# A change to a kernel

A Trainium2 kernel in Tile. Each change is traced through the code before it is run; then its result is given, and at the end why.

## The inputs

From the reference program:

~~~python
D_MODEL = 1024
BATCH = 1
SEQ = 256
DEPTH = 1
CHUNK = 64
N_META = 16
ATT_HEADS = 8
HEAD_DIM = 64
ATT_WIDTH = ATT_HEADS * HEAD_DIM
Q_BLOCK = 128
SSM_WIDTH = D_MODEL // 2
SSM_GROUP = 16
SSM_GROUPS = SSM_WIDTH // SSM_GROUP
SSM_STATE = 64
N_EXPERTS = 32
TOP_K = 4
D_EXPERT = D_MODEL
SWIGLU_LIMIT = 7.0
SWIGLU_ALPHA = 1.702
LN_EPS = 1e-5
DEEPNORM_ALPHA = (2.0 * DEPTH) ** 0.25
DEEPNORM_BETA = (8.0 * DEPTH) ** -0.25
Q_OFF = 0
K_OFF = Q_OFF + ATT_WIDTH
V_OFF = K_OFF + ATT_WIDTH
F_OFF = V_OFF + ATT_WIDTH
U_OFF = F_OFF + ATT_HEADS
GA_OFF = U_OFF + SSM_WIDTH
GB_OFF = GA_OFF + D_MODEL
IN_COLS = GB_OFF + D_MODEL
kernel_name = "hybrid_fox_s5_moe_deepnorm"
~~~

## The kernel

This version passes the check below. Parts that the changes do not touch are left out, as marked.

~~~python
import math
from contextlib import ExitStack
import concourse.bass as bass
import concourse.tile as tile
from concourse import mybir
from concourse.masks import make_identity
from concourse._compat import with_exitstack
F32 = mybir.dt.float32
F32R = mybir.dt.float32r
BF16 = mybir.dt.bfloat16
I32 = mybir.dt.int32
U32 = mybir.dt.uint32
AF = mybir.ActivationFunctionType
ALU = mybir.AluOpType
AX = mybir.AxisListType
PSUM = bass.MemoryType.PSUM
ENG = mybir.EngineType
P = 128
D = 1024
KD = D // P
SEQ = 256
NMETA = 16
T = SEQ + NMETA
NH = 8
DH = 64
NG = 32
NC_ = 16
# ... lines 28 to 34 stand in the diff
M0 = NMETA // 2
TOPK = 4
CAP = 64
EPS = 1e-5
ALPHA = 2.0 ** 0.25
MAGIC = 12582912.0
NEG = -3.0e38
V_OFF, F_OFF, U_OFF, GA_OFF, GB_OFF, IN_COLS = 1024, 1536, 1544, 2056, 3080, 4104
@with_exitstack
def hybrid_trunk_kernel(ctx: ExitStack, tc: tile.TileContext, x, meta, ln_in_g, ln_in_b, w_in, b_f,
                        w_up_a, w_up_b, w_o, a_re, a_im, log_dt, b_re, b_im, c_re, c_im, ssm_d,
                        w_glu, b_glu, ln1_g, ln1_b, w_router, b_router, w_gate, b_gate, w_up, b_up,
                        w_down, b_down, ln2_g, ln2_b, out):
    nc = tc.nc
    V, S, G, TE = nc.vector, nc.scalar, nc.gpsimd, nc.tensor
    def bc(ap, axis, n):
        a = ap.unsqueeze(axis)
        shape = list(a.shape)
        shape[axis] = n
        return a.broadcast_to(shape)
    x2 = x.rearrange("b t d -> (b t) d")
    out2 = out.rearrange("b t d -> (b t) d")
    const = ctx.enter_context(tc.tile_pool(name="const", bufs=1))
    keep = ctx.enter_context(tc.tile_pool(name="keep", bufs=1))
    wA = ctx.enter_context(tc.tile_pool(name="wA", bufs=NWA))
    front, scan, att = ExitStack(), ExitStack(), ExitStack()
    ps = front.enter_context(tc.tile_pool(name="ps", bufs=6, space=PSUM))
    fk = ctx.enter_context(tc.tile_pool(name="fk", bufs=1, side="right"))
    sp = scan.enter_context(tc.tile_pool(name="sp", bufs=1, side="right"))
    psb = scan.enter_context(tc.tile_pool(name="psb", bufs=1, space=PSUM))
    ap_ = att.enter_context(tc.tile_pool(name="ap", bufs=1, side="right"))
    order = ExitStack()
    order.enter_context(tc.manual_schedule(engines={ENG.PE, ENG.SP}))
    def pst(cols, dt=F32, rows=P):
        t = ps.tile([P, 512], F32, name="ps", tag="ps")
        return t[:rows, :cols]
    xall = ap_.tile([P, 2, D], F32, name="xall", tag="pr1")
    xt = [xall[:, i] for i in range(2)]
    mt = ap_.tile([P, D], F32, name="mt", tag="pr0")
    ident = const.tile([P, P], F32, name="ident")
    make_identity(nc, ident)
    R_ARE, R_AIM, R_L1G, R_L1B, R_L2G, R_L2B, NROW = 16, 32, 48, 56, 64, 72, 80
    R_BGLU, R_D, R_BF, NROW2 = 0, 4, 8, 9
    prow0 = sp.tile([P, P], F32, name="prow0", tag="y", bufs=1)
# ... lines 79 to 93 stand in the diff
        nc.sync.dma_start(xt[0][:, n * 512:(n + 1) * 512], x2[0:P, n * 512:(n + 1) * 512])
    nc.sync.dma_start(mt[:NMETA], meta)
# ... lines 96 to 101 stand in the diff
    nc.sync.dma_start(prow[R_L1G:R_L1G + 8], ln1_g.rearrange("l (k p) -> (l k) p", p=P))
# ... lines 103 to 134 stand in the diff
    qA = keep.tile([P, NH, SEQ], F32, name="qA", tag="gate0")
    kA = keep.tile([P, NH, T], F32, name="kA", tag="gate1")
    wrg = keep.tile([P, KD, NE], F32, name="wrg")
    rsum = keep.tile([P, 2 * NE], F32, name="rsum")
    iot = const.tile([P, CAP], F32, name="iot")
    ioe = const.tile([P, NE], F32, name="ioe")
    tri = const.tile([P, P], BF16, name="tri")
    onesb = const.tile([P, P], BF16, name="onesb")
    def rsqrt_steps(y, hv):
        r = hv.shape[0]
        ti = const.tile([P, 1], I32, name="nti", tag="nti", bufs=3)[:r]
        t = const.tile([P, 1], F32, name="nt", tag="nt", bufs=3)[:r]
        yield V.tensor_single_scalar(ti, hv.bitcast(I32), 1, ALU.logical_shift_right)
        yield V.tensor_scalar(y.bitcast(I32), ti, -1.0, float(0x5F3759DF - (1 << 22) - (1 << 31)),
                              op0=ALU.mult, op1=ALU.add)
        for _ in range(3):
            yield V.scalar_tensor_tensor(t, y, hv, y, op0=ALU.mult, op1=ALU.mult)
            yield V.scalar_tensor_tensor(y, t, -1.5, y, op0=ALU.add, op1=ALU.mult)
    def norm_steps(halves_, res, eps=EPS):
        r = halves_[0].shape[0]
        rs, nm, mv = (t_[:r] for t_ in res)
        st = const.tile([P, 2, 6], F32, name="st", tag="st", bufs=3)[:r]
        va = const.tile([P, 1], F32, name="va", tag="va", bufs=3)[:r]
        for c, h_ in enumerate(halves_):
            yield V.bn_stats(st[:, c], h_)
        yield V.bn_aggr(mv, st)
        yield V.tensor_scalar(va, mv[:, 1:2], eps, 0.5, op0=ALU.add, op1=ALU.mult)
        yield from rsqrt_steps(rs, va)
        yield V.scalar_tensor_tensor(nm, mv[:, 0:1], -1.0, rs, op0=ALU.mult, op1=ALU.mult)
    def norm_tiles():
        return [const.tile([P, n], F32, name=t_, tag=t_, bufs=5) for t_, n in (("rs", 1), ("nm", 1), ("mv", 2))]
    def steps(n, *gens):
        gens = list(gens)
        while gens and n != 0:
            n -= 1
            gens = [g for g in gens if next(g, None) is not None]
# ... lines 171 to 213 stand in the diff
        return S.copy(uT[:, j], project(wu, j, 0, T))
    res = [norm_tiles() for _ in range(3)]
    gens = [norm_steps([t_[:, 0:512], t_[:, 512:]], r_) for t_, r_ in zip(xt, res)]
    sq = sp.tile([NMETA, D], F32, name="sq", tag="E", bufs=2)
    with tc.manual_schedule(engines={ENG.DVE, ENG.Activation, ENG.Pool}):
        for t_ in (wfp, bz, Mz, qA, kA):
            G.memset(t_, 0.0)
        G.tensor_scalar(prow[0:16].rearrange("j (g p) -> j g p", g=2), bc(ldt, 2, NS), 1.0, 1.0,
                        op0=ALU.mult, op1=ALU.mult)
        pp = pst(16)
        TE.transpose(pp, prow0[:16], ident[:16, :16])
        S.copy(pcol0, pp)
        rs_m, nm_m, sm = (t_[:NMETA] for t_ in res[2])
        va_m = const.tile([P, 1], F32, name="va", tag="va", bufs=3)[:NMETA]
        S.activation(sq, mt[:NMETA], AF.Identity, accum_out=sm[:, 0:1])
        steps(4, gens[0])
        V.tensor_scalar_mul(nm_m, sm[:, 0:1], -1.0 / D)
        S.activation(sq, mt[:NMETA], AF.Square, bias=nm_m, accum_out=sm[:, 1:2])
        steps(4, gens[1], gens[0])
        steps(4, gens[0], gens[1])
        V.tensor_scalar(va_m, sm[:, 1:2], 0.5 / D, 0.5 * EPS, op0=ALU.mult, op1=ALU.add)
        g = rsqrt_steps(rs_m, va_m)
# ... lines 236 to 269 stand in the diff
    S.copy(pcol2[:, :NROW2], pp)
    with tc.issue_after(xn.ins):
        mark = u_tile(1)
    with tc.issue_after(mark.ins):
        for i in range(4):
            G.tensor_scalar(wfp[:, :, 32 * i:32 * i + NH], wf, 1.0, 1.0, op0=ALU.mult, op1=ALU.mult)
        G.memset(ones, 1.0)
        G.tensor_scalar(identb, ident, 1.0, 1.0, op0=ALU.mult, op1=ALU.mult)
        G.memset(cmask, 0.0)
        G.affine_select(out=cmask, in_=cmask, compare_op=ALU.is_ge, fill=NEG, base=0,
                        pattern=[[-1, P]], channel_multiplier=1)
        G.iota(iot, pattern=[[1, CAP]], base=1, channel_multiplier=0, allow_small_or_imprecise_dtypes=True)
        G.iota(ioe, pattern=[[1, NE]], base=0, channel_multiplier=0, allow_small_or_imprecise_dtypes=True)
        G.memset(tri, 1.0)
        G.affine_select(out=tri, in_=tri, compare_op=ALU.is_gt, fill=0.0, base=0,
                        pattern=[[1, P]], channel_multiplier=-1)
        G.memset(onesb, 1.0)
    def pt16(name):
        return sp.tile([P, NPAIR], F32, name=name)
    def texp(dst, src, tag):
        a, n, b = (pt16(f"{tag}{i}") for i in range(3))
        ni = sp.tile([P, NPAIR], I32, name=f"{tag}i")
        V.tensor_scalar(a, src, 88.0, -88.0, op0=ALU.min, op1=ALU.max)
# ... lines 293 to 303 left out
        V.tensor_mul(dst, b, ni.bitcast(F32))
    dt_, mag, th = pt16("dt"), pt16("mag"), pt16("th")
    texp(dt_, col(0, 16), "xa")
    V.tensor_mul(mag, col(R_ARE, 16), dt_)
# ... lines 308 to 333 left out
        V.scalar_tensor_tensor(sn, sn, c, h2, op0=ALU.add, op1=ALU.mult)
    V.scalar_tensor_tensor(sn, sn, 1.0, hw, op0=ALU.add, op1=ALU.mult)
    V.tensor_scalar_mul(cs, h2, -1.0 / f(14))
    for c in (1.0 / f(12), -1.0 / f(10), 1.0 / f(8), -1.0 / f(6), 1.0 / f(4), -1.0 / f(2)):
        V.scalar_tensor_tensor(cs, cs, c, h2, op0=ALU.add, op1=ALU.mult)
# ... lines 339 to 345 left out
    are, aim = col(R_ARE, 16), col(R_AIM, 16)
# ... lines 347 to 383 left out
        pt = pst(512)
# ... lines 385 to 419 left out
    def scan_b(u):
# ... lines 421 to 431 left out
        if h == 0:
            Ms[q] = pst(P)
        pt = pst(512)
        for i in range(2):
            for jj in range(2):
                c, c0 = (2 * i + jj) * P, 32 - 32 * jj
                TE.transpose(pt[:, c:c + P], bz[:, i, jj, c0:c0 + P], ident)
        S.copy(bT.rearrange("p a b n -> p (a b n)"), pt)
        for i in range(2):
            for jj in range(2):
                r, j = slice(64 * h + 32 * jj, 64 * h + 32 * jj + 32), j0 + jj
                TE.matmul(Ms[q][r, r], bz[:, i, jj, 96:128], cT[i][:, 32 * j:32 * j + 32], start=i == 0, stop=i == 1,
                          skip_group_check=True)
        if h == 1:
            for r in (slice(32 * j, 32 * j + 32) for j in range(4)):
                S.copy(Mz[r, q % 2, r], Ms[q][r, r])
            Ms[q] = Mz[:, q % 2]
        W = sp.tile([P, 2, 2, CH], F32, name="W", tag="p1", bufs=3)
        Ws[u] = W, bT, ux
    def scan_u(u):
# ... lines 452 to 457 left out
        ec, es = (bc(E[:, i, 2 * h:2 * h + 2], 2, 2) for i in range(2))
        src = pb[:, :, :2 * CH].rearrange("p j (r n) -> p j r n", r=2)
        p2 = sp.tile([P, 2, 2, CH], F32, name="p2", tag="p2", bufs=3)
        V.tensor_mul(W, src, ec)
        V.tensor_mul(p2, src, es)
        G.tensor_add(W[:, :, 0], W[:, :, 0], p2[:, :, 1])
        G.tensor_sub(W[:, :, 1], W[:, :, 1], p2[:, :, 0])
        for jj in range(2):
            mg = mag2[:, 2 * u + jj:2 * u + jj + 1].broadcast_to([P, CH])
            for i in range(2):
                V.tensor_tensor_scan(W[:, jj, i], mg, W[:, jj, i], 0.0, ALU.mult, ALU.add)
        p2 = sp.tile([P, 2, 2, CH], F32, name="p2", tag="p2", bufs=3)
        V.tensor_mul(p2, W, es)
        V.tensor_mul(W, W, ec)
# ... lines 472 to 479 stand in the diff
            pys[q] = pst(SEQ)
        py = pys[q]
        W = Ws[u][0]
        for o in range(2):
            for i in range(2):
                for jj in range(2):
                    j, r = 2 * u + jj, 64 * h + 32 * jj
                    c_ = cT[i][:, 32 * j:32 * j + 32] if o else cL[i][:, j]
                    TE.matmul(py[r:r + 32, o * P:(o + 1) * P], c_, W[:, jj, i, M0 - 1 + o:M0 - 1 + o + P],
                              start=o == 0 and i == 0, stop=o == 1 and i == 1, skip_group_check=True)
        if h == 1:
            TE.matmul(py[:, :P], Ms[q], uT[:, q, NMETA::2], start=False, stop=True, skip_group_check=True)
            y = sp.tile([P, T], F32, name="y", tag="y", bufs=1)[:, :SEQ]
            ya = sp.tile([P, T], F32, name="ya", tag="ya", bufs=1)[:, :SEQ]
            V.scalar_tensor_tensor(y.rearrange("p (m o) -> p o m", o=2),
                                   uT[:, q, NMETA:].rearrange("p (m o) -> p o m", o=2), col2(R_D + q),
                                   py.rearrange("p (o m) -> p o m", o=2), op0=ALU.mult, op1=ALU.add)
            S.activation(ya, y, AF.Square)
            V.tensor_scalar(ya, ya, 0.044715, 1.0, op0=ALU.mult, op1=ALU.add)
# ... lines 499 to 520 stand in the diff
    V.tensor_scalar_add(fx, pt, col2(R_BF))
    V.scalar_tensor_tensor(fa, fx, -1.0, fx, op0=ALU.mult, op1=ALU.min)
    S.activation(fa, fa, AF.Exp)
    S.activation(fa, fa, AF.Ln, bias=1.0)
    V.scalar_tensor_tensor(fx, fx, 0.0, fa, op0=ALU.min, op1=ALU.subtract)
    V.tensor_tensor_scan(Ft, ones, fx, 0.0, ALU.mult, ALU.add)
    for par, (ba, b2) in enumerate(((64, 96), (0, 32))):
        with tc.issue_after(amark.ins):
            S.copy(kA[b2:b2 + NH, par::2], bc(ident[b2:b2 + NH, b2 + par:b2 + NH:2], 2, T))
            S.copy(qA[ba:ba + NH, par::2], bc(ident[ba:ba + NH, ba + par:ba + NH:2], 2, SEQ))
        S.mul(kA[ba:ba + NH, par::2], bc(Ft[ba:ba + NH], 1, 4), -1.0)
        S.copy(qA[b2:b2 + NH, par::2], bc(Ft[b2:b2 + NH, NMETA:], 1, 4))
    def k_tile(j):
        pt = project(wk, j, 0, T)
        S.copy(kA[0:64, 2 * j], pt[0:64])
        S.copy(kA[64:128, 2 * j + 1], pt[64:128])
    def q_tile(j):
        pt = project(wq, j, NMETA, T)
        S.mul(qA[0:64, 2 * j], pt[0:64], 0.125)
        S.mul(qA[64:128, 2 * j + 1], pt[64:128], 0.125)
    vT = ap_.tile([P, 4, T], F32, name="vT")
    def v_tile(j):
        S.copy(vT[:, j], project(wv, j, 0, T))
    k_tile(0)
# ... lines 545 to 550 stand in the diff
    scan_b(0)
    scan_u(0)
    scan_b(1)
    tables(1)
# ... lines 555 to 560 left out
    wg = [wslice(GA_OFF)]
    pr = [ap_.tile([P, NH, NMETA + (i + 1) * P], F32, name=f"pr{i}", tag=f"pr{i}") for i in range(2)]
    def scores(h):
        for i in range(2):
            n = NMETA + (i + 1) * P
            sc = pst(n)
            TE.matmul(sc, qA[:, h, i * P:(i + 1) * P], kA[:, h, :n], start=True, stop=False)
            TE.matmul(sc[:, n - P:], identb, cmask, start=False, stop=True)
            sm = ap_.tile([P, 3], F32, name="sm", tag="sm", bufs=4)
            V.reduce_max(sm[:, 0:1], sc, AX.X, negate=True)
            S.activation(pr[i][:, h], sc, AF.Exp, bias=sm[:, 0:1], accum_out=sm[:, 1:2])
            V.reciprocal(sm[:, 2:3], sm[:, 1:2])
            S.mul(pr[i][:, h], pr[i][:, h], sm[:, 2:3])
# ... lines 574 to 595 left out
    wg.append(wslice(GA_OFF + 512))
    vmz = ap_.tile([P, 4, P], F32, name="vmz", tag="vmz")
    G.memset(vmz, 0.0)
    for j in range(4):
        for g in range(2):
            h = 2 * j + g
            S.copy(vmz[g * 64:g * 64 + 64, j, 16 * h:16 * h + 16], vT[g * 64:g * 64 + 64, j, 0:NMETA])
    vm = ap_.tile([P, 512], F32, name="vm")
    vn = ap_.tile([P, 2, 512], F32, name="vn", tag="vn")
    for dst, src in ((vm, lambda j: vmz[:, j]), (vn[:, 0], lambda j: vT[:, j, 16:144]),
                     (vn[:, 1], lambda j: vT[:, j, 144:272])):
        pt = pst(512)
        for j in range(4):
            TE.transpose(pt[:, j * P:(j + 1) * P], src(j), ident)
        S.copy(dst, pt)
    scan_u(5)
    scan_b(6)
    pm = ap_.tile([P, SEQ], F32, name="pm")
    pt = pst(SEQ)
    for i in range(2):
        pmc = ap_.tile([P, NH, NMETA], F32, name="pmc", tag="pmc", bufs=2)
# ... lines 617 to 624 stand in the diff
        for g in range(2):
            h = 2 * j + g
            pt = pst(384)
            TE.transpose(pt[:, 0:P], pr[0][:, h, 16:144], ident)
            TE.transpose(pt[:, P:2 * P], pr[1][:, h, 16:144], ident)
            TE.transpose(pt[:, 2 * P:3 * P], pr[1][:, h, 144:272], ident)
            pT = ap_.tile([P, 384], F32, name="pT", tag="pT", bufs=4)
            S.copy(pT, pt)
            pTs.append(pT)
        TE.matmul(pa, vm[:, j * P:(j + 1) * P], pm, start=True, stop=False, skip_group_check=True)
        for g in range(2):
            h = 2 * j + g
            TE.matmul(pa[g * 64:g * 64 + 64], vn[:, 0, h * 64:h * 64 + 64], pTs[g][:, 0:256],
                      start=False, stop=False, skip_group_check=True)
        for g in range(2):
# ... lines 640 to 649 stand in the diff
    scan_b(7)
    values(3)
    att.close()
    moe = ExitStack()
    wC = moe.enter_context(tc.tile_pool(name="wC", bufs=NWC, reuse_waits="tile"))
    pools = {"wA": wA, "wC": wC, "fk": fk, "keep": keep}
# ... lines 656 to 663 stand in the diff
    def expert_load(w, e, qtr, load=True):
# ... lines 665 to 672 stand in the diff
            nc.sync.dma_start(t_, w[0, e, qtr * 256:qtr * 256 + 256].rearrange("(k p) n -> p k n", p=P))
        return t_
    def prefetch(n):
        seq = [(w, e, qtr) for e in range(2) for w in (w_gate, w_up) for qtr in range(4)]
        seq += [(w_down, e, qtr) for qtr in range(4) for e in range(2)]
        for _ in range(n):
            w, e, qtr = seq[nload[0]]
            ready[(w.tensor.name, e, qtr)] = expert_load(w, e, qtr)
    prefetch(2)
    gate = [keep.tile([P, KD, SEQ], F32, name=f"gate{i}", tag=f"gate{i}") for i in range(2)]
    def gate_tile(i, hf_, j):
        S.activation(gate[i][:, 4 * hf_ + j], project(wg[2 * i + hf_], j, NMETA, T), AF.Tanh, scale=0.5)
# ... lines 685 to 690 left out
    wua = slab(w_up_a[0], 4)
    gate_tile(0, 1, 0)
    gate_tile(0, 1, 1)
    scan_out(6)
    gate_tile(0, 1, 2)
# ... lines 696 to 711 stand in the diff
    scan_out(7)
    up_a(2)
    up_a(3)
    wg.append(wslice(GB_OFF + 512))
# ... lines 716 to 719 left out
    wB = moe.enter_context(tc.tile_pool(name="wB", bufs=NWB, reuse_waits="tile"))
    pools["wB"] = wB
    wo = []
    for i in range(4):
        t_ = wB.tile([P, 2048], F32, name="w", tag="w").rearrange("p (k n) -> p k n", n=D)
        nc.sync.dma_start(t_, w_o[0, 256 * i:256 * i + 256].rearrange("(k p) n -> p k n", p=P))
        wo.append(t_)
# ... lines 727 to 734 left out
    wg_ = slab(w_glu[0], 4)
    for j in range(4):
        gate_tile(1, 1, j)
    prefetch(NWB - 4)
# ... lines 739 to 773 stand in the diff
    posm = keep.tile([P, 2, NE], F32, name="posm")
    over = keep.tile([P, 2, NE], F32, name="over")
    norms = [None, None]
    def raw(i):
        with tc.high_priority(offset=HP):
            rs, nm, mv = res_ = norm_tiles()
            g = norm_steps(po[i], res_, EPS / ALPHA ** 2)
            for n in range(2):
                steps(1, g)
                S.copy(z1[:, i, n * 512:n * 512 + 512], po[i][n])
            steps(-1, g)
            nb = mk.tile([P, NE], F32, name="nb", tag="nb")
            V.scalar_tensor_tensor(nb, rsum[:, :NE], nm, rsum[:, NE:], op0=ALU.mult, op1=ALU.add)
        norms[i] = rs, nm, nb
    def normed(i):
        rs, nm, _ = norms[i]
        S.activation(z1[:, i, :512], z1[:, i, :512], AF.Identity, scale=rs, bias=nm)
        V.tensor_scalar(z1[:, i, 512:], z1[:, i, 512:], rs, nm, op0=ALU.mult, op1=ALU.add)
    z1T = [None, None]
    xy = keep.tile([P, 2, KD, P], F32, name="xy", tag="gate0")
    XT = xy[:, 0]
    Ysb = xy[:, 1].rearrange("p k n -> p (k n)")
    def affine(k, out_, in_):
        if k % 2:
            V.tensor_scalar(out_, in_, col(R_L1G + k), col(R_L1B + k), op0=ALU.mult, op1=ALU.add)
        else:
            S.activation(out_, in_, AF.Identity, scale=col(R_L1G + k), bias=col(R_L1B + k))
    def transposed(i):
        z1T[i] = xy[:, 1] if i else fk.tile([P, KD, P], F32, name="z1T", tag="y2T")
        for k4 in range(2):
            pt = pst(512)
            for k in range(4):
                TE.transpose(pt[:, k * P:(k + 1) * P], z1[:, i, (4 * k4 + k) * P:(4 * k4 + k + 1) * P], ident)
            S.copy(z1T[i][:, 4 * k4:4 * k4 + 4].rearrange("p k n -> p (k n)"), pt)
    def route(i):
        pl = pst(NE)
        for k in range(KD):
            TE.matmul(pl, z1T[i][:, k], wrg[:, k], start=k == 0, stop=k == KD - 1)
# ... lines 812 to 817 left out
        with tc.high_priority(offset=HP):
# ... lines 819 to 822 left out
            V.tensor_tensor(oh, bc(ioe, 1, TOPK), bc(f8[:, :TOPK], 2, NE), ALU.is_equal)
            with nc.allow_low_precision(reason="sums of zeros and ones"):
                V.tensor_reduce(maskb[:, i], oh.rearrange("p j e -> p e j"), AX.X, ALU.add)
        return m8, oh
    def positions(i):
        pq = pst(NE)
# ... lines 829 to 832 left out
    def weigh(i, m8, oh):
        wt = mk.tile([P, 8], F32, name="wt", tag="wt")
        V.tensor_scalar_mul(wt[:, 4:5], m8[:, 0:1], -1.0)
        S.activation(wt[:, 0:4], m8[:, 0:4], AF.Exp, bias=wt[:, 4:5], accum_out=wt[:, 5:6])
        V.reciprocal(wt[:, 6:7], wt[:, 5:6])
        V.tensor_scalar_mul(wt[:, 0:4], wt[:, 0:4], wt[:, 6:7])
# ... lines 839 to 853 stand in the diff
            TE.matmul(pts[k // 4][:, (k % 4) * P:(k % 4 + 1) * P], z1[:, i, k * P:(k + 1) * P],
                      sel[:, i].rearrange("p e s -> p (e s)"), start=i == 0 and k % 4 == 0, stop=i == 1,
                      skip_group_check=True)
    def select(sel, p, i0, i1):
        V.tensor_tensor(sel[:, i0:i1], iot.unsqueeze(1).unsqueeze(1).broadcast_to([P, i1 - i0, 2, CAP]),
                        bc(posm[:, i0:i1, 2 * p:2 * p + 2], 3, CAP), ALU.is_equal)
    sel0 = mk.tile([P, 2, 2, CAP], F32, name="sel0", tag="sel0", bufs=1)
# ... lines 861 to 870 stand in the diff
        elif k == 3:
            r0 = route(0)
        elif k == 5:
            positions(0)
# ... lines 875 to 881 stand in the diff
    r1 = route(1)
    positions(1)
    select(sel0, 0, 1, 2)
    gather_mm(pts0, sel0, 1)
    for k in range(KD):
# ... lines 887 to 889 left out
    pq = pst(NE)
    for i in range(2):
        TE.matmul(pq, onesb, maskb[:, i], start=i == 0, stop=i == 1)
    cnt = keep.tile([P, NE + 1], F32, name="cnt")
    cnti = keep.tile([P, NE + 1], I32, name="cnti")
    V.tensor_copy(cnt[:, 0:NE], pq)
    V.reduce_max(cnt[:, NE:NE + 1], cnt[:, 0:NE], AX.X)
    V.tensor_copy(cnti, cnt)
    front.close()
    mp = moe.enter_context(tc.tile_pool(name="mp", bufs=1, side="right", reuse_waits="tile"))
    pg = moe.enter_context(tc.tile_pool(name="pg", bufs=2, space=PSUM, reuse_waits="tile"))
    py_ = moe.enter_context(tc.tile_pool(name="py", bufs=1, space=PSUM, reuse_waits="tile"))
    px = moe.enter_context(tc.tile_pool(name="px", bufs=2, space=PSUM, reuse_waits="tile"))
    ups = fk.tile([P, 2, 512], F32, name="ups", tag="y2T")
    acc = keep.tile([P, 2, D], F32, name="acc", tag="acc")
    def broadcast(r, n):
        pt = px.tile([P, 512], F32, name="px", tag="px")
        for k in range(4):
            TE.matmul(pt[:, k * P:(k + 1) * P], col(r + 4 * n + k).broadcast_to([P, P]), ident,
                      start=k == 0, stop=k == 3, skip_group_check=True)
        return pt
    def residual():
        for n in range(2):
            ns = slice(n * 512, n * 512 + 512)
            pg_, pb_ = broadcast(R_L1G, n), broadcast(R_L1B, n)
            for i in range(2):
                a = acc[:, i, ns]
                V.scalar_tensor_tensor(a, z1[:, i, ns], ALPHA, pg_, op0=ALU.mult, op1=ALU.mult)
                V.scalar_tensor_tensor(a, pb_, ALPHA, a, op0=ALU.mult, op1=ALU.add)
    def weights(p, sel):
        V.tensor_mul(sel, sel, bc(comb[:, :, 2 * p:2 * p + 2], 3, CAP))
        pt = px.tile([P, 512], F32, name="px", tag="px")
# ... lines 922 to 957 left out
    def activate(e, pgt, put):
        up = ups[:, e % 2]
        V.tensor_scalar_min(pgt, pgt, 7.0)
        S.activation(up, pgt, AF.Sigmoid, scale=1.702)
        V.tensor_mul(up, up, pgt)
        V.tensor_scalar(put, put, 7.0, -7.0, op0=ALU.min, op1=ALU.max)
        V.scalar_tensor_tensor(up, put, 1.0, up, op0=ALU.add, op1=ALU.mult)
        return up
    def act_T(up):
        pt = px.tile([P, 512], F32, name="px", tag="px")
        for j in range(4):
            TE.transpose(pt[:, j * P:(j + 1) * P], up[:, j * P:(j + 1) * P], ident)
        aT = mp.tile([P, 4, 2, CAP], F32, name="aT", tag="aT", bufs=2)
# ... lines 971 to 974 left out
        for qtr in range(4):
# ... lines 976 to 993 left out
    def down_bias(i):
        pt = px.tile([P, 512], F32, name="px", tag="px")
# ... lines 996 to 999 left out
        for n in range(2):
            pt = px.tile([P, 512], F32, name="px", tag="px")
            ns = slice(n * 512, n * 512 + 512)
            TE.matmul(pt, cbT[bs], bias[bs, ns], start=True, stop=True)
            V.tensor_add(acc[:, i, ns], acc[:, i, ns], pt)
    gb2 = []
    def norm_rows():
        gb2.append(keep.tile([P, 2, D], F32, name="gb2", tag="gate1"))
        for j, r in enumerate((R_L2G, R_L2B)):
            for n in range(2):
                S.copy(gb2[0][:, j, n * 512:n * 512 + 512], broadcast(r, n))
# ... lines 1011 to 1030 left out
    for qtr in range(3):
        for g in range(2):
            e = NE - 2 + g
            ready[w_down.tensor.name, e, qtr] = expert_load(w_down, e, qtr)
    lasts = [expert_load(w_down, NE - 2 + g, 3, load=False) for g in range(2)]
    for k in range(2):
        for g in range(2):
            part_load(lasts[g], w_down, NE - 2 + g, 3, k)
            ready[w_down.tensor.name, NE - 2 + g, 3] = lasts[g]
    order.close()
    anyc = nc.values_load(cnti[0:1, NE:NE + 1], min_val=0, max_val=SEQ)
    with tc.If(anyc > CAP):
        def slot(pool):
            return pool.tile([P, 2048], F32, name="w", tag="w")
        h1Td = slot(wB).rearrange("p (k t) -> p k t", k=KD)
        for k in range(KD):
            pt = px.tile([P, 512], F32, name="px", tag="px")
            for i in range(2):
                TE.transpose(pt[:, i * P:(i + 1) * P], z1[:, i, k * P:(k + 1) * P], ident)
            affine(k, h1Td[:, k], pt[:, :SEQ])
        with tc.For_i(0, NE, 1) as e:
            ce = nc.values_load(cnti[0:1, bass.ds(e, 1)], min_val=0, max_val=SEQ)
            with tc.If(ce > CAP):
                def weights_of(w, pool):
                    ts = []
                    for qtr in range(4):
                        ts.append(slot(pool).rearrange("p (k n) -> p k n", n=D))
                        nc.sync.dma_start(ts[-1], w[0, bass.ds(e, 1), qtr * 256:qtr * 256 + 256]
                                          .rearrange("o (k p) n -> p (o k) n", p=P))
                    return ts
                scr = slot(wC)
                a, sg, br, bu = scr[:, 0:512], scr[:, 512:1024], scr[0:1, 1024:], scr[32:33, 1024:]
                nc.sync.dma_start(br, b_gate[0, bass.ds(e, 1), :])
                nc.sync.dma_start(bu, b_up[0, bass.ds(e, 1), :])
                aT = slot(wB).rearrange("p (k t) -> p k t", k=KD)
                wg_e, wu_e = weights_of(w_gate, wB), weights_of(w_up, wA)
                for i in range(2):
                    for n in range(2):
                        ns = slice(n * 512, n * 512 + 512)
                        pts = []
                        for ws, bb_, r, tag in ((wg_e, br, 0, "pg"), (wu_e, bu, 32, "pu")):
                            pt = pg.tile([P, 512], F32, name=tag, tag=tag)
                            TE.matmul(pt, ones[r:r + 1, 0:P], bb_[:, ns], start=True, stop=False)
                            for k in range(KD):
                                TE.matmul(pt, h1Td[:, k, i * P:(i + 1) * P], ws[k // 2][:, k % 2, ns],
                                          start=False, stop=k == KD - 1)
                            pts.append(pt)
                        V.tensor_scalar_min(a, pts[0], 7.0)
                        S.activation(sg, a, AF.Sigmoid, scale=1.702)
                        V.tensor_mul(sg, sg, a)
                        V.tensor_scalar(a, pts[1], 7.0, -7.0, op0=ALU.min, op1=ALU.max)
                        V.scalar_tensor_tensor(a, a, 1.0, sg, op0=ALU.add, op1=ALU.mult)
                        pt = px.tile([P, 512], F32, name="px", tag="px")
                        for j in range(4):
                            TE.transpose(pt[:, j * P:(j + 1) * P], a[:, j * P:(j + 1) * P], ident)
                        V.tensor_copy(aT[:, 4 * n:4 * n + 4, i * P:(i + 1) * P],
                                      pt.rearrange("p (k t) -> p k t", k=4))
                wd_e = weights_of(w_down, wA)
                for i in range(2):
                    for n in range(2):
                        ns = slice(n * 512, n * 512 + 512)
                        pt = px.tile([P, 512], F32, name="px", tag="px")
                        for k in range(KD):
                            TE.matmul(pt, aT[:, k, i * P:(i + 1) * P], wd_e[k // 2][:, k % 2, ns],
                                      start=k == 0, stop=k == KD - 1)
                        V.scalar_tensor_tensor(acc[:, i, ns], pt, over[:, i, bass.ds(e, 1)], acc[:, i, ns],
                                               op0=ALU.mult, op1=ALU.add)
    with tc.manual_schedule(engines={ENG.PE, ENG.SP, ENG.DVE, ENG.Activation, ENG.Pool}):
        fin = [[pg.tile([P, 512], F32, name=t_, tag=t_) for t_ in ("pg", "pu")] for _ in range(2)]
        def sums(i):
            for n in range(2):
                TE.matmul(fin[i][n], ident, acc[:, i, n * 512:n * 512 + 512], start=True, stop=False)
# ... lines 1103 to 1106 left out
        def store(i, ns):
            (nc.scalar if i else nc.sync).dma_start(out2[i * P:(i + 1) * P, ns], acc[:, i, ns])
        def centred(i, c0, c1):
            ns = slice(c0, c1)
            V.scalar_tensor_tensor(acc[:, i, ns], fin[i][c0 // 512][:, c0 % 512:c0 % 512 + c1 - c0], res[i][2][:, 0:1],
                                   gm[:, ns], op0=ALU.subtract, op1=ALU.mult)
        def shifted(i, c0, c1):
            ns = slice(c0, c1)
            V.scalar_tensor_tensor(acc[:, i, ns], acc[:, i, ns], res[i][0], bt_[:, ns], op0=ALU.mult, op1=ALU.add)
            store(i, ns)
        def on_pool(i, c0, c1):
            ns = slice(c0, c1)
            S.activation(acc[:, i, ns], fin[i][c0 // 512][:, c0 % 512:c0 % 512 + c1 - c0], AF.Identity,
                         scale=res[i][0], bias=res[i][1])
            G.tensor_mul(acc[:, i, ns], acc[:, i, ns], gm[:, ns])
            G.tensor_add(acc[:, i, ns], acc[:, i, ns], bt_[:, ns])
# ... lines 1123 to 1145 left out
def kernel(**inputs):
# ... lines 1147 to 1153 left out
    for name in _INS:
        a = _np.ascontiguousarray(inputs[name])
        arrays[f"in_{name}_dram"] = a
        args.append(nc.dram_tensor(f"in_{name}_dram", a.shape, _mybir.dt.from_np(a.dtype), kind="ExternalInput").ap())
    for i, (shape, dtype) in enumerate(_OUTS):
        dt = _mybir.dt.from_np(_np.dtype(dtype))
        args.append(nc.dram_tensor(f"out_{i}_dram", shape, dt, kind="ExternalOutput").ap())
# ... lines 1161 to 1164 left out
~~~

## The check

Each version is built for the chip and then run in the instruction-level simulator with its race detector on. The run must end, and the outputs must be finite and agree with the reference within bounds. A version can fail by a data race, a semaphore race, a deadlock, NaN or inf, wrong values, a read of memory that it has not written, or a refusal by the build. The simulator fills memory that was never written with NaN and refuses most reads of bytes that still belong to an earlier tile. Tile gives a tile its slot at its first write; tiles of one tag take their slots in the order in which the code first writes them, while other ready work may be reordered; a deadlock over slots is found when the kernel is built.

## Change 1, to the kernel above

~~~diff
--- before.py
+++ after.py
@@ -28,7 +28,7 @@
 NS = 64
 NPAIR = NG // 2
 NE = 32
-NWA, NWB, NWC = 4, 7, 4
+NWA, NWB, NWC = 6, 7, 4
 NLEV = 9
 HP = 120
 CH = T // 2
@@ -79,15 +79,15 @@
     prow = sp.tile([P, P], F32, name="prow")
     prow2 = sp.tile([P, P], F32, name="prow2", tag="ya", bufs=1)
     ldt = sp.tile([16, 2], F32, name="ldt")
-    def slab(src, kt, parts=2):
-        n = src.shape[1] // 2
+    def slab(src, kt):
+        n = src.shape[1]
         src = src.rearrange("(k p) n -> p k n", p=P)
-        vs = []
-        for i in range(2):
-            v_ = wA.tile([P, 2048], F32, name="w", tag="w")[:, :kt * n].rearrange("p (k n) -> p k n", n=n)
-            nc.sync.dma_start(v_, src[:, :, i * n:(i + 1) * n])
-            vs.append(v_)
-        return vs
+        nk, ks = 2048 // n, []
+        for k0 in range(0, kt, nk):
+            v_ = wA.tile([P, 2048], F32, name="w", tag="w").rearrange("p (k n) -> p k n", n=n)
+            nc.sync.dma_start(v_, src[:, k0:k0 + nk])
+            ks += [v_[:, k] for k in range(nk)]
+        return ks
     def wslice(c0):
         return slab(w_in[0, :, c0:c0 + 512], KD)
     for n in range(2):
@@ -96,6 +96,7 @@
     nc.sync.dma_start(xt[1], x2[P:2 * P, :])
     nc.sync.dma_start(prow0[0:8], ln_in_g.rearrange("(k p) -> k p", p=P))
     nc.sync.dma_start(prow0[8:16], ln_in_b.rearrange("(k p) -> k p", p=P))
+    wu = wslice(U_OFF)
     nc.sync.dma_start(ldt, log_dt.rearrange("l (j g) -> (l j) g", g=2))
     nc.sync.dma_start(prow[R_ARE:R_ARE + 16], a_re.rearrange("l (j g) p -> (l j) (g p)", g=2))
     nc.sync.dma_start(prow[R_AIM:R_AIM + 16], a_im.rearrange("l (j g) p -> (l j) (g p)", g=2))
@@ -103,32 +104,28 @@
     nc.sync.dma_start(prow[R_L1B:R_L1B + 8], ln1_b.rearrange("l (k p) -> (l k) p", p=P))
     nc.sync.dma_start(prow[R_L2G:R_L2G + 8], ln2_g.rearrange("l (k p) -> (l k) p", p=P))
     nc.sync.dma_start(prow[R_L2B:R_L2B + 8], ln2_b.rearrange("l (k p) -> (l k) p", p=P))
-    wu = wslice(U_OFF)
-    wf = sp.tile([P, KD, NH], F32, name="wf")
-    nc.sync.dma_start(wf, w_in[0, :, F_OFF:U_OFF].rearrange("(k p) n -> p k n", p=P))
     G.memset(prow2[:NROW2], 0.0)
     nc.sync.dma_start(prow2[R_BGLU:R_BGLU + 4], b_glu.rearrange("l (k p) -> (l k) p", p=P))
     nc.sync.dma_start(prow2[R_D:R_D + 4], ssm_d.rearrange("l (q g) c -> (l q) (g c)", g=8))
     nc.sync.dma_start(prow2[R_BF:R_BF + 1].rearrange("o (a b) -> o a b", b=32)[:, :, :NH], bc(b_f, 1, 4))
-    bt = [ap_.tile([P, NPAIR, NC_], F32, name=f"bt{i}", tag="pT", bufs=4) for i in range(2)]
-    for t_, a in zip(bt, (b_re, b_im)):
-        nc.sync.dma_start(t_, a.rearrange("l (j g) p c -> (l g p) j c", g=2))
     ctt = ap_.tile([P, 2, 4, NS], F32, name="ctt", tag="vmz")
     ct = [ctt[:, i] for i in range(2)]
     for t_, a in zip(ct, (c_re, c_im)):
         nc.sync.dma_start(t_, a.rearrange("l (q g) c p -> (l g c) q p", g=8))
+    bt = [ap_.tile([P, NPAIR, NC_], F32, name=f"bt{i}", tag="pT", bufs=4) for i in range(2)]
+    for t_, a in zip(bt, (b_re, b_im)):
+        nc.sync.dma_start(t_, a.rearrange("l (j g) p c -> (l g p) j c", g=2))
+    wf = sp.tile([P, KD, NH], F32, name="wf")
+    nc.sync.dma_start(wf, w_in[0, :, F_OFF:U_OFF].rearrange("(k p) n -> p k n", p=P))
     wk = wslice(512)
+    wq = wslice(0)
     wr = sp.tile([P, KD, NE], F32, name="wr")
     brow = sp.tile([1, NE], F32, name="brow")
-    nc.sync.dma_start(wr, w_router[0].rearrange("(k p) n -> p k n", p=P))
-    nc.sync.dma_start(brow, b_router)
     identb = ap_.tile([P, P], BF16, name="identb")
-    identr = const.tile([P, P], F32R, name="identr")
     cmask = ap_.tile([P, P], BF16, name="cmask")
     ones = const.tile([P, T], F32, name="ones")
     warm = const.tile([P, 1], F32, name="warm")
     S.activation(warm, ident[:, 0:1], AF.Identity)
-    S.copy(identr, ident)
     wfp = ap_.tile([P, KD, P], F32, name="wfp", tag="vn")
     bz = sp.tile([P, 2, 2, 160], F32, name="bz")
     Mz = sp.tile([P, 2, P], F32, name="Mz")
@@ -171,43 +168,15 @@
     pcol0 = sp.tile([P, 16], F32, name="pcol0")
     pcol = keep.tile([P, NROW], F32, name="pcol")
     pcol2 = keep.tile([P, 16], F32, name="pcol2")
-    hTh = fk.tile([P, KD, T], F32R, name="hTh", tag="hTh")
-    hTl = fk.tile([P, KD, T], F32R, name="hTl", tag="hTl")
+    hT = fk.tile([P, KD, T], F32, name="hT", tag="hT")
     def col(r, n=1):
         return pcol[:, r:r + n]
     def col2(r, n=1):
         return pcol2[:, r:r + n]
-    def lo(eng, dst, full, hi):
-        eng.tensor_sub(dst, full, hi.bitcast(F32))
-    whs = fk.tile([P, 4, 512], F32R, name="whs", tag="whs")
-    wls = fk.tile([P, 4, 512], F32R, name="wls", tag="wls")
-    piece = [0]
-    def halves(views, w=P, low=True, hi=()):
-        out = []
-        with tc.high_priority(offset=HP):
-            for v_, eng in views:
-                nk = v_.shape[1]
-                i = piece[0] % 4
-                piece[0] += 1
-                wh, wl = (t_[:, i, :nk * w].rearrange("p (k n) -> p k n", n=w) for t_ in (whs, wls))
-                if eng in hi:
-                    V.tensor_copy(wh, v_)
-                else:
-                    S.copy(wh, v_)
-                if low:
-                    lo(eng, wl, v_, wh)
-                out += [(wh[:, k], wl[:, k]) for k in range(nk)] if low else [(wh, wl)]
-        return out
-    def mm3(pt, lh, ll, rh, rl, first, last):
-        TE.matmul(pt, lh, rh, start=first, stop=False)
-        TE.matmul(pt, lh, rl, start=False, stop=False)
-        TE.matmul(pt, ll, rh, start=False, stop=last)
     def project(w, j, n0, n1):
-        v_ = w[j // 2][:, :, (j % 2) * P:(j % 2 + 1) * P]
-        hl = halves([(v_[:, 0:4], V), (v_[:, 4:8], G)])
         pt = pst(n1 - n0)
         for k in range(KD):
-            mm3(pt, *hl[k], hTh[:, k, n0:n1], hTl[:, k, n0:n1], k == 0, k == KD - 1)
+            TE.matmul(pt, w[k][:, j * P:(j + 1) * P], hT[:, k, n0:n1], start=k == 0, stop=k == KD - 1)
         return pt
     uT = sp.tile([P, 4, T], F32, name="uT")
     def u_tile(j):
@@ -236,34 +205,25 @@
         steps(-1, gens[0], gens[1], g)
         V.tensor_mul(nm_m, nm_m, rs_m)
         xn = S.activation(xt[0], xt[0], AF.Identity, scale=res[0][0], bias=res[0][1])
-        pp = pst(NROW)
-        TE.transpose(pp, prow[:NROW], ident[:NROW, :NROW])
-        V.tensor_copy(pcol, pp)
-        w0 = halves([(wu[0][:, 0:4, 0:P], V), (wu[0][:, 4:8, 0:P], G)], low=False)
         for n in range(2):
             ns = slice(n * 512, n * 512 + 512)
             V.tensor_scalar(xt[1][:, ns], xt[1][:, ns], res[1][0], res[1][1], op0=ALU.mult, op1=ALU.add)
             G.tensor_scalar(mt[:NMETA, ns], mt[:NMETA, ns], res[2][0][:NMETA], res[2][1][:NMETA],
                             op0=ALU.mult, op1=ALU.add)
-        lo(V, w0[0][1], wu[0][:, 0:4, 0:P], w0[0][0])
-        lo(G, w0[1][1], wu[0][:, 4:8, 0:P], w0[1][0])
         for k in range(KD):
             pt = pst(T)
             ks = slice(k * P, (k + 1) * P)
             for i in range(2):
                 TE.transpose(pt[:, NMETA + i * P:NMETA + (i + 1) * P], xt[i][:, ks], ident)
             TE.transpose(pt[:, 0:NMETA], mt[:NMETA, ks], ident[:NMETA, :NMETA])
-            hf_ = sp.tile([P, T], F32, name="hf_", tag="p2", bufs=3)
-            eng = G if k in (1, 3, 5) else V
-            S.activation(hf_, pt, AF.Identity, scale=pcol0[:, k:k + 1], bias=pcol0[:, 8 + k:9 + k])
-            if eng is G:
-                G.tensor_scalar(hTh[:, k], hf_, 1.0, 1.0, op0=ALU.mult, op1=ALU.mult)
+            if k % 2:
+                V.tensor_scalar(hT[:, k], pt, pcol0[:, k:k + 1], pcol0[:, 8 + k:9 + k], op0=ALU.mult, op1=ALU.add)
             else:
-                V.tensor_copy(hTh[:, k], hf_)
-            lo(eng, hTl[:, k], hf_, hTh[:, k])
-        pt = pst(T)
-        for k in range(KD):
-            mm3(pt, *(t_[:, k % 4] for t_ in w0[k // 4]), hTh[:, k], hTl[:, k], k == 0, k == KD - 1)
+                S.activation(hT[:, k], pt, AF.Identity, scale=pcol0[:, k:k + 1], bias=pcol0[:, 8 + k:9 + k])
+        pt = project(wu, 0, 0, T)
+        pp = pst(NROW)
+        TE.transpose(pp, prow[:NROW], ident[:NROW, :NROW])
+        V.tensor_copy(pcol, pp)
         amark = S.copy(uT[:, 0], pt)
     pp = pst(NROW2)
     TE.transpose(pp, prow2[:NROW2], ident[:NROW2, :NROW2])
@@ -472,8 +432,6 @@
         G.tensor_sub(W[:, :, 0, M0 - 1:], W[:, :, 0, M0 - 1:], p2[:, :, 1, M0 - 1:])
         G.tensor_add(W[:, :, 1, M0 - 1:], W[:, :, 1, M0 - 1:], p2[:, :, 0, M0 - 1:])
     y2T = fk.tile([P, 4, SEQ], F32, name="y2T", tag="y2T", bufs=1)
-    y2hl = keep.tile([P, 2, 4, SEQ], F32R, name="y2hl", tag="acc")
-    y2h, y2l = y2hl[:, 0], y2hl[:, 1]
     def scan_out(u):
         q, h = u // 2, u % 2
         if h == 0:
@@ -499,22 +457,10 @@
             V.tensor_mul(ya, ya, y)
             S.activation(ya, ya, AF.Tanh, scale=math.sqrt(2.0 / math.pi))
             V.scalar_tensor_tensor(y2T[:, q], ya, 1.0, y, op0=ALU.add, op1=ALU.mult)
-            S.copy(y2h[:, q], y2T[:, q])
-            lo(G, y2l[:, q], y2T[:, q], y2h[:, q])
     tables(0)
     u_tile(2)
     u_tile(3)
-    wsum = sp.tile([P, 2, NE], F32, name="wsum")
-    G.tensor_mul(wrg, wr, bc(col(R_L1B, KD), 2, NE))
-    V.tensor_reduce(wsum[:, 1], wrg.rearrange("p k n -> p n k"), AX.X, ALU.add)
-    G.tensor_mul(wrg, wr, bc(col(R_L1G, KD), 2, NE))
-    V.tensor_reduce(wsum[:, 0], wrg.rearrange("p k n -> p n k"), AX.X, ALU.add)
-    V.tensor_add(wsum[0:1, 1], wsum[0:1, 1], brow)
-    pt = pst(2 * NE)
-    TE.matmul(pt, ones[:, 0:P], wsum.rearrange("p a n -> p (a n)"), start=True, stop=True)
-    S.copy(rsum, pt)
-    wq = wslice(0)
-    pt = project([wfp], 0, 0, T)
+    pt = project([wfp[:, k] for k in range(KD)], 0, 0, T)
     fx = sp.tile([P, T], F32, name="fx", tag="y", bufs=1)
     fa = sp.tile([P, T], F32, name="fa", tag="ya", bufs=1)
     Ft = ap_.tile([P, T], F32, name="Ft")
@@ -545,6 +491,8 @@
     k_tile(1)
     k_tile(2)
     wv = wslice(V_OFF)
+    nc.sync.dma_start(wr, w_router[0].rearrange("(k p) n -> p k n", p=P))
+    nc.sync.dma_start(brow, b_router)
     k_tile(3)
     q_tile(0)
     q_tile(1)
@@ -617,8 +565,8 @@
         S.copy(pmc, pr[i][:, :, 0:NMETA])
         TE.transpose(pt[:, i * P:(i + 1) * P], pmc.rearrange("p h s -> p (h s)"), ident)
     S.copy(pm, pt)
-    yahl = keep.tile([P, 2, 4, SEQ], F32R, name="yahl", tag="z1")
-    yah, yal = yahl[:, 0], yahl[:, 1]
+    ya_ = keep.tile([P, 2, 4, SEQ], F32, name="ya_", tag="z1")
+    yaT, ybT = ya_[:, 0], ya_[:, 1]
     def values(j):
         pa = pst(SEQ)
         pTs = []
@@ -640,10 +588,18 @@
             h = 2 * j + g
             TE.matmul(pa[g * 64:g * 64 + 64, P:], vn[:, 1, h * 64:h * 64 + 64], pTs[g][:, 256:384],
                       start=False, stop=True, skip_group_check=True)
-        S.mul(yah[:, j], pa, 0.5 / ALPHA)
-        V.scalar_tensor_tensor(yal[:, j], pa, 0.5 / ALPHA, yah[:, j].bitcast(F32), op0=ALU.mult, op1=ALU.subtract)
+        S.mul(yaT[:, j], pa, 0.5 / ALPHA)
     values(0)
     scan_out(4)
+    wsum = sp.tile([P, 2, NE], F32, name="wsum")
+    G.tensor_mul(wrg, wr, bc(col(R_L1B, KD), 2, NE))
+    V.tensor_reduce(wsum[:, 1], wrg.rearrange("p k n -> p n k"), AX.X, ALU.add)
+    G.tensor_mul(wrg, wr, bc(col(R_L1G, KD), 2, NE))
+    V.tensor_reduce(wsum[:, 0], wrg.rearrange("p k n -> p n k"), AX.X, ALU.add)
+    V.tensor_add(wsum[0:1, 1], wsum[0:1, 1], brow)
+    pt = pst(2 * NE)
+    TE.matmul(pt, ones[:, 0:P], wsum.rearrange("p a n -> p (a n)"), start=True, stop=True)
+    S.copy(rsum, pt)
     values(1)
     values(2)
     scan_u(6)
@@ -656,8 +612,17 @@
     ready = {}
     nload = [0]
     slots = [("wC", "w")] * NWC + [("wB", "w")] * (NWB - 4) + [("wA", "w")] * NWA + [("keep", "gate1")]
-    slots += [("wB", "w")] * 4 + [("fk", t_) for t_ in ("whs", "wls", "hTh", "hTl")]
+    slots += [("wB", "w")] * 4 + [("fk", "hT")]
     first = slots[:NWC + NWB + NWA - 3] + [("keep", "acc")] + slots[NWC + NWB + NWA - 3:]
+    def homes():
+        yield from first
+        n = len(first)
+        while True:
+            for s_ in slots:
+                if s_ != ("keep", "gate1") or n < 12 * NE - 40:
+                    n += 1
+                    yield s_
+    home = homes()
     def part_load(t_, w, e, qtr, k):
         r = 256 * qtr + 128 * k
         nc.sync.dma_start(t_[:, k], w[0, e, r:r + 128])
@@ -665,8 +630,7 @@
         key = (w.tensor.name, e, qtr)
         if key in ready:
             return ready.pop(key)
-        n = nload[0]
-        pool, tag = first[n] if n < len(first) else slots[(n - len(first)) % len(slots)]
+        pool, tag = next(home)
         nload[0] += 1
         t_ = pools[pool].tile([P, 2048], F32, name="w", tag=tag).rearrange("p (k n) -> p k n", n=D)
         if load:
@@ -696,16 +660,13 @@
     gate_tile(0, 1, 3)
     wg.append(wslice(GB_OFF))
     prefetch(2)
-    def up(w, yh, yl, d):
-        n = w[0].shape[2] // P
-        v_ = w[d // n][:, :, (d % n) * P:(d % n + 1) * P]
-        hl = halves([(v_, G if d % 2 else V)])
+    def up(w, y, d):
         pt = pst(SEQ)
         for k in range(4):
-            mm3(pt, *hl[k], yh[:, k], yl[:, k], k == 0, k == 3)
+            TE.matmul(pt, w[k][:, d * P:(d + 1) * P], y[:, k], start=k == 0, stop=k == 3)
         return pt
     def up_a(d):
-        pt = up(wua, yah, yal, d)
+        pt = up(wua, yaT, d)
         V.scalar_tensor_tensor(gate[0][:, d], gate[0][:, d], 1.0, pt, op0=ALU.add, op1=ALU.mult)
     up_a(0)
     up_a(1)
@@ -739,35 +700,28 @@
     wub = slab(w_up_b[0], 4)
     bh = mk.tile([P, 4], F32, name="bh")
     V.tensor_scalar_mul(bh, col2(R_BGLU, 4), 0.5)
-    ybh, ybl = yah, yal
     for j in range(4):
-        pt = up(wg_, y2h, y2l, j)
+        pt = up(wg_, y2T, j)
         tg = mk.tile([P, SEQ], F32, name="tg", tag="tg")
         S.activation(tg, pt, AF.Tanh, scale=0.25, bias=bh[:, j:j + 1])
-        V.scalar_tensor_tensor(tg, tg, 1.0, y2T[:, j], op0=ALU.add, op1=ALU.mult)
-        S.copy(ybh[:, j], tg)
-        lo(V, ybl[:, j], tg, ybh[:, j])
+        V.scalar_tensor_tensor(ybT[:, j], tg, 1.0, y2T[:, j], op0=ALU.add, op1=ALU.mult)
     po = [pw.tile([P, 2, 512], F32, name="po", tag="po"), [pst(512), pst(512)]]
     po[0] = [po[0][:, n] for n in range(2)]
     for i in range(2):
         for k in range(KD):
             ts = slice(NMETA + i * P, NMETA + (i + 1) * P)
             pt = po[i][k // 4][:, (k % 4) * P:(k % 4 + 1) * P]
-            for j, h_ in enumerate((hTh, hTl)):
-                TE.matmul(pt, h_[:, k, ts], identr, start=j == 0 and k % 4 == 0, stop=False, skip_group_check=True)
+            TE.matmul(pt, hT[:, k, ts], ident, start=k % 4 == 0, stop=False, skip_group_check=True)
     bias = bp.tile([3 * NE, D], F32, name="bias")
     for j, src in enumerate((b_gate, b_up, b_down)):
         nc.sync.dma_start(bias[NE * j:NE * j + NE], src[0])
-    mTh = fk.tile([P, KD, SEQ], F32R, name="mTh", tag="hTh")
-    mTl = fk.tile([P, KD, SEQ], F32R, name="mTl", tag="hTl")
+    mT = fk.tile([P, KD, SEQ], F32, name="mT", tag="hT")
     prefetch(NWA)
     for d in range(KD):
-        pt = up(wub, ybh, ybl, d)
+        pt = up(wub, ybT, d)
         m2 = mk.tile([P, SEQ], F32, name="m2", tag="m2")
         V.scalar_tensor_tensor(m2, gate[1][:, d], 1.0, pt, op0=ALU.add, op1=ALU.mult)
-        V.scalar_tensor_tensor(m2, m2, 0.125 / ALPHA, gate[0][:, d], op0=ALU.mult, op1=ALU.add)
-        S.copy(mTh[:, d], m2)
-        lo(V, mTl[:, d], m2, mTh[:, d])
+        V.scalar_tensor_tensor(mT[:, d], m2, 0.125 / ALPHA, gate[0][:, d], op0=ALU.mult, op1=ALU.add)
     z1 = keep.tile([P, 2, D], F32, name="z1", tag="z1")
     comb = keep.tile([P, 2, NE], F32, name="comb")
     maskb = keep.tile([P, 2, NE], BF16, name="maskb")
@@ -839,15 +793,12 @@
         V.tensor_mul(oh, oh, bc(wt[:, 0:4], 2, NE))
         V.tensor_reduce(comb[:, i], oh.rearrange("p j e -> p e j"), AX.X, ALU.add)
         V.scalar_tensor_tensor(over[:, i], posm[:, i], float(CAP), comb[:, i], op0=ALU.is_gt, op1=ALU.mult)
-    def mm3_acc(pt, lh, ll, rh, rl, last):
-        TE.matmul(pt, lh, rh, start=False, stop=False, skip_group_check=True)
-        TE.matmul(pt, lh, rl, start=False, stop=False, skip_group_check=True)
-        TE.matmul(pt, ll, rh, start=False, stop=last, skip_group_check=True)
+    def output(i, k):
+        for n in range(2):
+            TE.matmul(po[i][n], mT[:, k, i * P:(i + 1) * P], wo[k // 2][:, k % 2, n * 512:n * 512 + 512],
+                      start=False, stop=k == KD - 1, skip_group_check=True)
     for k in range(KD):
-        v_ = wo[k // 2][:, k % 2].rearrange("p (a n) -> p a n", a=2)
-        hl = halves([(v_[:, 0:1], V), (v_[:, 1:2], G)], w=512)
-        for n in range(2):
-            mm3_acc(po[0][n], mTh[:, k, 0:P], mTl[:, k, 0:P], *hl[n], k == KD - 1)
+        output(0, k)
     raw(0)
     def gather_mm(pts, sel, i):
         for k in range(KD):
@@ -861,10 +812,7 @@
     pts0 = pw.tile([P, 2, 512], F32, name="po", tag="po")
     pts0 = [pts0[:, n] for n in range(2)]
     for k in range(KD):
-        v_ = wo[k // 2][:, k % 2].rearrange("p (a n) -> p a n", a=2)
-        hl = halves([(v_[:, 0:1], V), (v_[:, 1:2], G)], w=512)
-        for n in range(2):
-            mm3_acc(po[1][n], mTh[:, k, P:], mTl[:, k, P:], *hl[n], k == KD - 1)
+        output(1, k)
         if k == 1:
             transposed(0)
             normed(0)
@@ -875,7 +823,7 @@
             select(sel0, 0, 0, 1)
         elif k == 6:
             gather_mm(pts0, sel0, 0)
-    prefetch(2 + 4 + 4)
+    prefetch(2 + 4 + 1)
     raw(1)
     transposed(1)
     normed(1)
~~~

### Trace

1. The diff, in order.
 - NWA goes from 4 to 6.
 - `slab` cuts by K blocks, not column halves, and returns a list of per-k views.
 - DMAs move: `wu` earlier, `bt`, `wf` and `wq` reordered, `wr` and `brow` after `wv`.
 - `identr`, `hTh`, `hTl`, `whs`, `wls`, `halves`, `mm3` go. `hT` (F32, tag "hT") comes.
 - `project` is one fp32 matmul per k. The `pcol` copy moves behind the first projection.
 - `y2hl` goes. `yahl` becomes `ya_` (tag "z1"). The `wsum` block moves behind `scan_out(4)`.
 - `slots` and `first` change, and a generator `homes` picks tags, skipping gate1 late.
 - `up`, the GLU, `po`, `mT` and `output` use fp32. The last prefetch is 7, not 10.

2. `slab` shapes. For `wslice`, n=512, kt=8, nk=4: k0=0 and 4, two tiles of 4x512=2048 elements, eight views [128,512]. For `w_up_a[0]` read as 512x1024, n=1024, nk=2: two tiles, four views. `w_glu[0]` has n=512, kt=4: one tile, four views. `project` reads `w[k][:, j*P:(j+1)*P]`, k to 7, j to 3, last column 512. `up` reads d to 7 on 1024 columns. `wfp` passes as eight [128,128] views with j=0. Row block k of the weight meets row block k of `hT`. Indices close.

3. wA slots, first trips. wu takes 1,2; wk 3,4; wq 5,6, none waiting. wv needs 1,2: readers of `wu` end at `u_tile(3)`, earlier in PE order. wg0 needs 3,4: last reader `k_tile(3)`, earlier. wg1 takes wq's pair, wua wv's, `wslice(GB_OFF)` wg0's, `wslice(GB_OFF + 512)` wg1's, whose reader `gate_tile(0, 1, 3)` stands before it. `wg_` takes one of wg2's, `wub` the other plus one of wua's. Some of these reads are in omitted lines. The printed consumers need only tiles requested earlier.
 `prefetch(NWA)` then asks for six: one of wua, two of wg3, wg_, two of wub. The wub readers, `up(wub, ybT, d)`, come later in code. Can SP stall PE? Those matmuls need only `wub`, `ybT` and PSUM, and the `wub` and `bias` DMAs were queued before the prefetch. SP waits and PE proceeds; no cycle.

4. Moved DMAs. `wr` and `brow` stand on SP behind `wv`, which waits only for `u_tile(3)`. Their first printed readers, `G.tensor_mul(wrg, wr, ...)` and `V.tensor_add(wsum[0:1, 1], ..., brow)`, come after `scan_out(4)`, so they are written under the same names first. `wf` is read under `issue_after(mark.ins)`, later. `ldt` has its DMA before the Pool op on it. `bt` and `ctt` have different tags, so their swap changes no slot order.

5. The ordered block. DVE, ACT, Pool and PE all follow the code here. For k=0 PE transposes three pieces filling columns 0:16, 16:144 and 144:272, and ACT writes `hT[:, 0]`; k=1 goes to DVE; k=7 to DVE. Both read `pcol0`, copied earlier by ACT. With six ps slots, the k=6 tile waits for the k=0 evacuation, which waits for nothing later. Then `project(wu, 0, 0, T)` needs all eight `hT` parts; the `prow` transpose and `V.tensor_copy(pcol, pp)` follow. Does anything before that copy read `pcol`? The block uses only `pcol0`; `col(...)` starts with `texp` afterwards. GpSimd touches only SBUF, and DVE has one PSUM tensor input with fp32 output to SBUF. Legal.

6. PSUM around the moved `wsum`. After `scan_out(4)`, `pys[2]` is held and `Ms[3]` from `scan_b(6)` is held. `pt = pst(2 * NE)` makes three; it frees on `S.copy(rsum, pt)`, which depends on Pool, DVE and the queued DMAs. `values(1)` then needs `pa` and transposes. Six slots suffice, and nothing held needs a later SP item. `wsum` is in `sp`, which `scan_out(7)` still uses later. `rsum` is first read in `raw(0)`, later.

7. The po banks. `start=k % 4 == 0` clears the bank's bits on k=0 and again on k=4, which lies in another bank. k=1..3 find clear bits on their own columns and overwrite, as the Trainium skill's PSUM page states for `first_mm`. `output` then adds on set bits across 512 columns, with eight matmuls per bank and stop at k=7. The scale 1/ALPHA stays in `yaT` and in `0.125 / ALPHA`; the `ident` product copies `hT`. Values agree with the old form without the split halves.

8. Reused tags. `mT` shares "hT": last `hT` reads are the po matmuls, before `up(wub, ...)` in PE order. `ybT` is half of `ya_`; `z1` takes that tag in `raw(0)`, after all `up` reads. `y2T` feeds the GLU matmuls and `ybT`; its tag passes to `z1T` later. In `V.scalar_tensor_tensor(mT[:, d], m2, ...)`, `m2` is written one line above.

9. Load homes. slots: 4 wC + 3 wB + 6 wA + gate1 + 4 wB + hT = 19. `first` cuts at 4+7+6-3=14, adds acc, then five: 20. Prefetches: 2+2+3+6+7=20, the same number. The first 13 avoid gate1, wanted because `gate[1]` is live until the last `up`. Index 13 is gate1, 14 acc, 15..18 wB (wo's slots, read out by `output(1, 7)`), 19 hT (mT read out). `seq` has 24 entries, so 20 fit. A [P,2048] tile is 8192 B; hT is 8x272x4=8704 B, so it fits.

10. Does acc or gate1 close a cycle? Index 14 is w_up, expert 1, quarter 2; the old acc load (index 12) was w_up, expert 1, quarter 0. `acc` is first written in `residual`, whose call is omitted; the old version already needed expert 1's up weights read by then, unless the call stood between quarters of one expert, which no printed line shows.
 gate1 afterwards: loads 20+13=33, 52, ..., 337; 356 is skipped since 344 is reached. The old cycle used 32+20*17=372. `norm_rows` takes gate1 for `gb2`, held to the end. It had to follow load 372, so it also follows 337. Index 20 reuses wC's load 0, gate of expert 0, consumed first.

11. Space per partition. wA +2x8192=+16384. fk: two 8704 and two 8192 out (33792), one 8704 in: -25088. `identr` -512. Tag acc stays 8192. Net shrinks by 9216 B, in every phase where both pools are open.

12. Fallback path. wB: h1Td, aT, four of wg_e = six of seven. wA: four wu_e, then four wd_e; two are free and two wait for wu_e, whose reads precede. scr is in wC. Closes.

13. Weighing. No fault found. Riskiest is the acc slot holding expert 1's third up quarter before `residual` writes it; it rests on `first` placing the acc load behind the same expert's up weights as before, and on Tile's release wait. gate1 closes with `n < 12 * NE - 40`. Left over: omitted lines that might interleave `residual` more finely or use a removed name. The forecast is a pass.

Verdict before the run: it passes the check (chance of passing: 88 in 100).

### Result

The version deadlocked.

~~~text
DeadlockException: Deadlock detected!
Tile w_5827 (needed by I-5766, BassTileConditionalBlock from kernel.py::990) is waiting for a slot of tag 'w' (without tag= or offset=, a tile's tag is its name) of pool 'wC' (bufs=4); all of that tag's slots are held by w_5739, w_5741, w_5743, w_5745.
If the tiles on a line above must be live at the same time, raise bufs= for their tag or give some of them another tag.
  line 1109, in kernel: with _tile.TileContext(nc, schedule_with_timeline_sim=True) as tc:
~~~

## Trying a fix

The conditional block I-5766 needs w_5827, `scr = slot(wC)`, while four `wC` tiles stay held. Numbers two apart fit consecutive final loads. The last pair's down products likely follow the `If`, in left-out lines completing `sums`, so loads 376 to 383 may outlive it. With 19 homes and gate1 skipped from 344, these eight take wB, wB, hT, four wC, wB. The change's `slots` and `homes` set this off: the old order gave one wB, four fk, three wC. The fallback needs six of seven wB, four of six wA, one of four wC, so `wB` is short too. At most 1 + 2 + 3 + one hT = 7 can stay live. This repair supplies an eighth home and aims the tail: an fk tag `wx`, with loads 382 and 383 in wA.

~~~diff
--- before.py
+++ after.py
@@ -613,5 +613,5 @@
     nload = [0]
     slots = [("wC", "w")] * NWC + [("wB", "w")] * (NWB - 4) + [("wA", "w")] * NWA + [("keep", "gate1")]
-    slots += [("wB", "w")] * 4 + [("fk", "hT")]
+    slots += [("wB", "w")] * 4 + [("fk", t_) for t_ in ("hT", "wx")]
     first = slots[:NWC + NWB + NWA - 3] + [("keep", "acc")] + slots[NWC + NWB + NWA - 3:]
     def homes():
@@ -622,5 +622,5 @@
                 if s_ != ("keep", "gate1") or n < 12 * NE - 40:
                     n += 1
-                    yield s_
+                    yield s_ if n <= 12 * NE - 2 else ("wA", "w")
     home = homes()
     def part_load(t_, w, e, qtr, k):
@@ -824,5 +824,5 @@
         elif k == 6:
             gather_mm(pts0, sel0, 0)
-    prefetch(2 + 4 + 1)
+    prefetch(2 + 4 + 2)
     raw(1)
     transposed(1)
~~~

With 21 first homes and 20 per round, gate1 ends at load 334. Loads 376 to 383 take wB, hT, wx, three wC, two wA, leaving exactly 6 wB, 4 wA and 1 wC. Loads 382 and 383 follow 367 and 368, gate or up weights read before the down products. `wx` adds 8192 B against 9216 B saved. A second fault in left-out lines, or a race hidden by the deadlock, remains possible; a pass is more likely. Chance of passing: 82 in 100.

The patched version deadlocked.

~~~text
DeadlockException: Deadlock detected!
Tile w_5839 (needed by I-5766, BassTileConditionalBlock from kernel.py::990) is waiting for a slot of tag 'w' (without tag= or offset=, a tile's tag is its name) of pool 'wA' (bufs=6); only 2 of that tag's slots are held (by w_5745, w_5746), but this control-flow block can't start until as many are free as its body uses.
If the tiles on a line above must be live at the same time, raise bufs= for their tag or give some of them another tag.
  line 1109, in kernel: with _tile.TileContext(nc, schedule_with_timeline_sim=True) as tc:
~~~

### A second try, on top of the first

The first try's patch fell short: the wait of `scr` in `wC` is gone, and w_5839 now waits in `wA`, where w_5745 and w_5746, homes of loads 382 and 383, hold two of six slots. The arithmetic that counted four slots for the fallback was wrong. The body calls `slot(wA)` eight times, four for `wu_e` and four for `wd_e`; with `NWA` at 6 their rotation uses all six. The block starts only with that many free, so reuse inside the body does not help. Four live slots suffice, since `wd_e` is loaded after the last matmul on `wu_e`. This repair caps the body at four `wA` tiles: `wd_e` is loaded into the tiles of `wu_e`. Moving both loads out, with the fallback's six `wB` tiles and one `wC` tile left as they are, would need two more homes, for which the saved space has no room.

~~~diff
--- before.py
+++ after.py
@@ -1000,8 +1000,8 @@
             ce = nc.values_load(cnti[0:1, bass.ds(e, 1)], min_val=0, max_val=SEQ)
             with tc.If(ce > CAP):
-                def weights_of(w, pool):
+                def weights_of(w, pool, old=()):
                     ts = []
                     for qtr in range(4):
-                        ts.append(slot(pool).rearrange("p (k n) -> p k n", n=D))
+                        ts.append(old[qtr] if old else slot(pool).rearrange("p (k n) -> p k n", n=D))
                         nc.sync.dma_start(ts[-1], w[0, bass.ds(e, 1), qtr * 256:qtr * 256 + 256]
                                           .rearrange("o (k p) n -> p (o k) n", p=P))
@@ -1034,5 +1034,5 @@
                         V.tensor_copy(aT[:, 4 * n:4 * n + 4, i * P:(i + 1) * P],
                                       pt.rearrange("p (k t) -> p k t", k=4))
-                wd_e = weights_of(w_down, wA)
+                wd_e = weights_of(w_down, wA, wu_e)
                 for i in range(2):
                     for n in range(2):
~~~

The body now makes 4 wA, 6 wB and 1 wC tiles; held are 2 of 6, 1 of 7 and 3 of 4, so every count fits exactly. Tile makes the down DMAs wait for the up matmuls that read the same tiles, and the next round's up DMAs wait for the down matmuls, so values stay right. No space is added. What the deadlock hid, in left-out lines or the run itself, is the remaining risk. Chance of passing: 85 in 100.

The patched version passed the check.

The pass confirms that both slot counts now fit: the body makes four `wA` tiles beside the two held. The patch cures the fault, for the check; the patched version was not run on a chip. It gives up the overlap of two `wd_e` loads with the up matmuls. The first try's "four of six wA" is false: that body used six, so the two `wA` slots in its "1 + 2 + 3 + one hT = 7" were not there to hold, and only five loads could stay live in those homes until the second try. Its "likely" readers after the `If` are guessed from left-out lines. No run tested `prefetch(2 + 4 + 2)` alone.

## Why change 1 failed

A conditional block is scheduled as one unit, and the second message gives its rule: it starts only when, for each tag, as many slots are free as the tiles made in its body use. Tiles made before the block that can be read only after it count against that, while reuse between tiles inside the body does not lower it below `bufs`. The passing kernel met the rule with no slack: its last eight loads left one wC, six wB and all four wA slots free, exactly the demand.

The second run showed the other half of the rule. Raising `NWA` to 6 raised the block's demand on `wA` from four slots to six, since the body made eight tiles there. No weight that outlives the block could therefore stay in `wA` until `wd_e` took over the tiles of `wu_e`.

On a chip. The build stops while the instructions are being ordered, so no program exists and nothing reaches a chip.

The trace in hindsight. Step 12 went wrong: "wB: h1Td, aT, four of wg_e = six of seven" and "scr is in wC. Closes." It counted the block's own tiles against the full `bufs`, as if no expert weights were live. Nothing was checked about the loads left in `ready` just before `with tc.If(anyc > CAP):`. The printed lines place eight `w_down` loads directly before it, with no consumer between.

The same step had the wA demand in hand: "two are free and two wait for wu_e" means that the body uses all six. The first try overlooked this and put two live loads there.

Step 9 had the 19 slots and the 20 entries of `first`, and step 10 ran gate1 to 337 and 356. Continuing to 383 would have shown wC full and only four wB slots free against six.

Step 13 then ranked the acc slot as the riskiest place and named neither the fallback nor its pools.

To carry over. When a change alters a rotating list of slots or a pool's `bufs`, run the rotation to its last load, list which slots the tiles still unread hold at a following conditional block, and compare the remainder per tag with what that block uses: the number of tiles of that tag made in its body, up to `bufs`.
